# A change to a kernel

A Trainium2 kernel in raw Bass. Each change is traced through the code before it is run; then its result is given, and at the end why.

## The inputs

From the reference program:

~~~python
D_MODEL = 1024
BATCH = 1
SEQ = 512
DEPTH = 2
N_MEM = 256
HEAD_DIM = 64
ROPE_DIM = HEAD_DIM // 4
ROPE_THETA = 500000.0
RMS_EPS = 1e-6
N_TOK_HEADS = 12
N_MEM_HEADS = 4
MIX_WIDTH = (N_TOK_HEADS + N_MEM_HEADS) * HEAD_DIM
MEM_Q = N_MEM_HEADS * HEAD_DIM
D_FF = ((8 * D_MODEL // 3 + 255) // 256) * 256
Q_BLOCK = 128
DSA_KV_RANK = 128
DSA_NOPE = HEAD_DIM - ROPE_DIM
IDX_HEADS = 8
IDX_DIM = 64
DSA_TOPK_MAX = 256
DSA_COLS = [N_TOK_HEADS * HEAD_DIM, DSA_KV_RANK, ROPE_DIM,
            IDX_HEADS * IDX_DIM, IDX_DIM, IDX_HEADS, MEM_Q]
NSA_GROUPS = 2
NSA_HPG = N_TOK_HEADS // NSA_GROUPS
CMP_LEN = 32
CMP_STRIDE = 16
CMP_HIDDEN = 128
SLC_LEN = 64
SLC_TOP_MAX = 16
WIN = 512
NSA_Q_BLOCK = 64
FORCE_SCORE = 1e9
NSA_KV = NSA_GROUPS * HEAD_DIM
NSA_COLS = [N_TOK_HEADS * HEAD_DIM, NSA_KV, NSA_KV, NSA_KV, NSA_KV, NSA_KV, NSA_KV,
            N_TOK_HEADS * 3, MEM_Q]
N_A = (DEPTH + 1) // 2
N_B = DEPTH // 2
N_MIXERS = 2
N_GLA_LAYERS = (DEPTH + 1) // 2
def setup_inputs(seed=0):
    out = dict(first_inputs(seed))
    for name, value in second_inputs(seed + 1).items():
        if name != "x":
            out[name + "_2"] = value
    return out
def setup_inputs(seed=0):
    import zlib
    import numpy as np
    out = dict(_drawn_inputs(seed))
    spreads = {}
    factors = {'mem_norm': 8.0,
     'dsa_ckv_norm': 4.453,
     'nsa_cmp_pos_k': 64.0,
     'gla_b_gate_up_2': 8.0,
     'swa_sinks_2': 8.0,
     'ffn_norm': 3.913,
     'nsa_cmp_pos_v': 5.606,
     'nsa_cmp_k_w1': 4.038,
     'nsa_cmp_k_w2': 3.84}
    for name, (base, spread) in spreads.items():
        noise = np.random.default_rng([zlib.crc32(name.encode()), seed]).standard_normal(out[name].shape)
        drawn = base * np.exp(spread * noise) if base else spread * noise
        out[name] = __import__('jax').numpy.asarray(drawn.astype(out[name].dtype))
    for name, factor in factors.items():
        out[name] = (out[name] * factor).astype(out[name].dtype)
    return out
~~~

## The kernel

This version passes the check below. Parts that the changes do not touch are left out, as marked.

~~~python
import math
from contextlib import ExitStack
import numpy as np
import concourse.bass as bass
from concourse import mybir
F32 = mybir.dt.float32
F32R = mybir.dt.float32r
BF16 = mybir.dt.bfloat16
I32 = mybir.dt.int32
ALU = mybir.AluOpType
ACT = mybir.ActivationFunctionType
AX = mybir.AxisListType
P = 128
SEQ, D, N_MEM, DEPTH = 512, 1024, 256, 2
KT = D // P
TT = SEQ // P
# ... lines 17 to 24 left out
GLA_HEADS, GLA_CHUNK = 4, 64
N_CHUNK = SEQ // GLA_CHUNK
# ... lines 27 to 38 left out
GLA_STAGES = [("scores", 0), ("scores", 1), ("outputs", 0), ("scores", 2), ("sum", 0), ("outputs", 1), ("norm", 0), ("scores", 3),
              ("sum", 1), ("outputs", 2), ("norm", 1), ("sum", 2), ("outputs", 3), ("norm", 2), ("sum", 3), ("norm", 3)]
def inverse_of(job):
    return job.replace("sum", "inv")
def plan():
    jobs = [("memsum", 0)]
    for l in range(DEPTH):
        jobs += [(f"mk{l}.{j}", 1) for j in range(2)] + [(f"mv{l}", 2)]
        if l == 0:
            jobs += [("sum.attn0", 0)]
    jobs += [("ckv", 1), ("ckvsum", 0), ("kidx", 1), ("qidx0", 1), ("rope.kidx", 0)]
    for j in range(1, 4):
        jobs += [(f"qidx{j}", 1), (f"rope.qidx{j - 1}", 0)]
    jobs += [("widx", 1), ("rope.qidx3", 0), ("dsa_k", 1), ("dsa_v", 0), ("rope.dsa_k", 0)]
    jobs += [(f"q0.{j}", 1) for j in range(6)] + [(f"rope.q0.{j}", 0) for j in range(6)]
    jobs += [(f"qmem0.{j}", 1) for j in range(2)]
    for l in range(DEPTH):
        if l == 1:
            for s in ("kc", "vc"):
                jobs += [(f"{s}{g}", 1) for g in range(2)]
            jobs += [(f"ks{g}", 1) for g in range(2)] + [(f"kw{g}", 1) for g in range(2)]
            jobs += [("cmp_hk", 0), ("cmp_hv", 0)]
            jobs += [(f"rope.ks{g}", 0) for g in range(2)] + [(f"rope.kw{g}", 0) for g in range(2)]
            jobs += [("cmp_k", 0), ("cmp_v", 0)]
            jobs += [("q1.0", 1)]
            for j in range(1, 6):
                jobs += [(f"q1.{j}", 1), (f"rope.q1.{j - 1}", 0)]
            jobs += [("vsw.a", 0), ("vsw.b", 2), ("rope.q1.5", 0), ("gates", 1)]
            jobs += [(f"qmem1.{j}", 1) for j in range(2)]
        jobs += [(f"cat{l}.{j}", 0) for j in range(KT)]
        jobs += [(f"wo{l}.{j}", 1) for j in range(KT)]
        jobs += [(f"sum.ffn{l}", 0)]
        jobs += [(f"up{l}.{j}", 1) for j in range(2 * FT)]
        jobs += [(f"down{l}.{j}", 3) for j in range(KT)]
        jobs += [("sum.attn1" if l == 0 else "sum.final", 0)]
    jobs += [("sum.mixpre0", 0), ("glr", 1)]
    jobs += [(f"gk{h}", 1) for h in range(4)] + [(f"gq{h}", 1) for h in range(4)]
    for h in range(4):
# ... lines 77 to 83 stand in the diff
            jobs += [("sum.mixpre1", 0)] + [(f"sq{j}", 1) for j in range(KT)] + [(f"sk{g}", 1) for g in range(2)] + [("sv", 1)]
            jobs += [(f"scat.{j}", 0) for j in range(KT)]
        jobs += [(f"mix{l}.{j}", 1) for j in range(KT)]
        jobs += [(f"sum.mixpost{l}", 0), (f"sum.mlppre{l}", 0)]
        for half in range(2):
            jobs += [(f"mup{l}{half}.{j}", 1) for j in range(HALF_FT)]
            jobs += [(f"mdown{l}{half}.{j}", 2) for j in range(KT)]
        jobs += [(f"sum.mlppost{l}", 0)]
    return [j for job in jobs for j in ([job, (inverse_of(job[0]), 0)] if "sum" in job[0] and "gosum" not in job[0] else [job])]
JOBS = plan()
JOB, CHUNK, SMALL = {}, {}, {}
_chunks = _small = 0
for _n, (_name, _c) in enumerate(JOBS):
    JOB[_name], CHUNK[_name], SMALL[_name] = _n, _chunks, _small
    _chunks += _c
    _small += _c == 0
N_CHUNKS = _chunks
ROOTS = [name for name, _ in JOBS if "sum" in name]
BURSTS = ["mixpre0", "mlppre0", "mixpre1", "mlppre1"]
FIRST = {"mem0": "mk0.0", "mem1": "mk1.0", "attn0": "mk1.0", "ffn0": "up0.0", "attn1": "kc0", "ffn1": "up1.0", "mixpre0": "glr",
         "mlppre0": "mup00.0", "mixpre1": "sq0", "mlppre1": "mup10.0"}
SUMS = ["mem", "attn0", "ffn0", "attn1", "ffn1", "final", "mixpre0", "mixpost0", "mlppre0", "mlppost0",
        "mixpre1", "mixpost1", "mlppre1", "mlppost1"]
SUMMED = ["mixpost0", "mlppost0", "mixpost1", "mlppost1"]
NORMS = ["mem0", "mem1", "attn0", "ffn0", "attn1", "ffn1", "mixpre0", "mlppre0", "mixpre1", "mlppre1"]
UNITS = [("dsa", 48), ("mem0", 16), ("nsa0", 54), ("nsa1", 54), ("mem1", 16), ("swa0", 32), ("swa1", 32)]
UNIT0 = {n: sum(c for _, c in UNITS[:k]) for k, (n, _) in enumerate(UNITS)}
STAGED = {"dsa": 0, "mem0": 12, "nsa0": 16, "nsa1": 22, "mem1": 28, "swa0": 32, "swa1": 40}
PER_PAIR = {n: 18 if n.startswith("nsa") else 8 for n, _ in UNITS}
STREAMS = [[("dsa", 6, 0), ("mem0", 1, 0), ("mem0", 1, 1)],
           [("nsa0", 3, 0), ("nsa1", 3, 0), ("mem1", 1, 0), ("mem1", 1, 1)],
           [("swa0", 4, 0), ("swa1", 4, 0)]]
def attention_unit(kind, u):
    if kind.startswith("nsa"):
        hh, r = divmod(u, 9)
        return (hh, (r - 1) // 2, 1 + (r - 1) % 2) if r else (hh, 0, 0)
    return u // 4, u % 4, 1
# ... lines 121 to 130 left out
        per = PER_PAIR[kind]
# ... lines 132 to 148 left out
def program(nc, A):
    with ExitStack() as ctx:
        def sb(name, shape, dt=F32, where=ctx):
            return where.enter_context(nc.sbuf_tensor(name, shape, dt))
        def sem(name):
            return ctx.enter_context(nc.semaphore(name))
# ... lines 155 to 243 left out
        with ExitStack() as s:
            gq = sb("gq", [P, 4, SEQ], where=s)
            gk = sb("gk", [P, 4, SEQ], where=s)
            gv = sb("gv", [P, TT, D], where=s)
            gsilu = sb("gsilu", [P, KT, SEQ], where=s)
            gla_mask = sb("gla_mask", [P, P], I32, s)
            k_inv = sb("k_inv", [P, 4, SEQ], where=s)
            decay = sb("decay", [P, 4, N_CHUNK], where=s)
            with ExitStack() as s2:
                glr = sb("glr", [P, SEQ], where=s2)
                w_gate = sb("w_gate", [16, 4 * P], where=s2)
                g_ab = sb("g_ab", [P, SEQ], where=s2)
                g_la = sb("g_la", [P, SEQ], where=s2)
                g_cum = sb("g_cum", [P, SEQ], where=s2)
                g_exp = sb("g_exp", [P, SEQ], where=s2)
                g_inv = sb("g_inv", [P, SEQ], where=s2)
                g_end = sb("g_end", [P, SEQ], where=s2)
                g_reset = sb("g_reset", [P, SEQ], where=s2)
            k_endT = sb("k_endT", [P, 2, TT, P], where=s)
            state = sb("state", [P, 2, N_CHUNK, 2 * P], where=s)
            attT = sb("attT", [P, 2, TT, P], where=s)
            g_o = [gk, k_inv]
        with ExitStack() as s:
            sq_q = sb("sq_q", [P, KT, SEQ], where=s)
            sk = sb("sk", [P, 2, SEQ], where=s)
            sv = sb("sv", [P, TT, P], where=s)
            sv_b = sb("sv_b", [1, P], where=s)
            one_row = sb("one_row", [1, P], where=s)
            k_swa = [sb(f"k_swa_{part}", [P, 2, SEQ], F32R, s) for part in ("hi", "lo")]
            q_swa = sb("q_swa", [P, 2 * SWA_PAIRS, SEQ], F32R, s)
            q_stage2 = sb("q_stage2", [P, 2, SEQ], F32R, s)
            rawmax = sb("rawmax", [P, 9], where=s)
            sinkexp = sb("sinkexp", [P, 9], where=s)
            o_tok2 = sb("o_tok2", [P, TT, D], where=s)
        with ExitStack() as s:
            mact_hi = sb("mact_hi", [P, HALF_FT, SEQ], F32R, s)
            mact_lo = sb("mact_lo", [P, HALF_FT, SEQ], F32R, s)
            m = sb("m", [P, KT, SEQ], where=s)
# ... lines 282 to 287 stand in the diff
        hi_ready, lo_ready = sem("hi_ready"), sem("lo_ready")
        chunks_used = sem("chunks_used")
        small_done = sem("small_done")
        evacuated = [sem(f"evacuated{b}") for b in range(2)]
        consts_made = sem("consts_made")
        sq_done, sq_added = sem("sq_done"), sem("sq_added")
        h_made, h_rounded = sem("h_made"), sem("h_rounded")
        h_ready = [sem("h_ready_even"), sem("h_ready_odd")]
        diag_ready = sem("diag_ready")
        act_made, act_rounded, act_ready = sem("act_made"), sem("act_rounded"), sem("act_ready")
        x_normed, m_scaled = sem("x_normed"), sem("m_scaled")
        x_added = [sem("x_added_even"), sem("x_added_odd")]
        ckv_normed, roped = sem("ckv_normed"), sem("roped")
        idx_ready, idx_relu, idx_added, idx_chain = sem("idx_ready"), sem("idx_relu"), sem("idx_added"), sem("idx_chain")
        dsa_masked = sem("dsa_masked")
        q_staged, pos0_staged = sem("q_staged"), sem("pos0_staged")
        q_rounded, q_split, k_rounded, k_split = sem("q_rounded"), sem("q_split"), sem("k_rounded"), sem("k_split")
        scores_ready, max_ready, probs_ready = sem("scores_ready"), sem("max_ready"), sem("probs_ready")
        transposed, pv_done, o_done = sem("transposed"), sem("pv_done"), sem("o_done")
        probT_ready = [sem("probT_ready0"), sem("probT_ready1")]
        rawmax_ready, sum_ready, rinv_ready, sink_ready = sem("rawmax_ready"), sem("sum_ready"), sem("rinv_ready"), sem("sink_ready")
        oscale_ready = sem("oscale_ready")
        cat_rounded = sem("cat_rounded")
# ... lines 311 to 317 stand in the diff
        relu_done, stored = sem("relu_done"), sem("stored")
        def col(name, k=0):
            n = GAINS.index(name) * KT + k if name in GAINS else len(GAINS) * KT + EXTRA.index(name)
            return cols[:, n:n + 1]
        def wait_evacuated(eng, name, later=0):
            n = JOB[name]
            eng.wait_ge(evacuated[n % 2], n // 2 + 1 + later)
        def wait_product(eng, name, later=0):
            chunks = dict(JOBS)[name]
            if chunks:
                eng.wait_ge(chunks_used, CHUNK[name] + chunks + later)
            else:
                eng.wait_ge(small_done, SMALL[name] + 1)
        def of(name):
            return bank[JOB[name] % 2]
        ROPES = ["kidx"] + [f"qidx{j}" for j in range(4)] + ["dsa_k"] + [f"q0.{j}" for j in range(6)] + \
                [f"{s}{g}" for s in ("ks", "kw") for g in range(2)] + [f"q1.{j}" for j in range(6)]
        def rope_tile(name):
            if name == "kidx":
                return kidx[:, :], kidx[:, :], rope_t0
            if name.startswith("qidx"):
                t = qidx[:, int(name[4]), :]
                return t, t, rope_t0
            if name == "dsa_k":
                return dsa_k[:, :], dsa_k[:, :], rope_t0
            if name.startswith("q0."):
                t = q0[:, int(name[3]), :]
                return t, t, rope_t0
            if name.startswith("q1."):
                return q1[:, int(name[3]), :], q1r[:, int(name[3]) % 2, :], rope_t1
            t = k_raw[:, 2 * (name[1] == "w") + int(name[2]), :]
            return t, t, rope_t1
        def output_of(kind):
            return {"dsa": o_tok0, "mem0": o_tok0, "nsa0": o_tok1, "nsa1": o_tok1, "mem1": o_tok1}.get(kind, o_tok2)
        def split_queries(kind):
            return {"dsa": (q_dsa, 0, 0), "nsa0": (q_nsa, 0, 6), "nsa1": (q_nsa, 6, 6), "swa0": (q_swa, 0, 12), "swa1": (q_swa, 8, 12)}[kind]
        def staged(kind):
# ... lines 355 to 362 left out
        def _(sp):
            def load(t, per=0, i=0):
                if per or t >= RAW:
                    sp.wait_ge(lo_ready, t - RAW + 1 + per * i)
                src = A["weights"][t] if not per else \
                    A["weights"][bass.ds(i * per + t, 1)].rearrange("a p n -> p (a n)")
                sp.dma_start(w_raw[:, t % RAW, :], src).then_inc(raw_loaded[t % RAW], 16)
# ... lines 370 to 378 left out
        def _(pool):
# ... lines 380 to 394 left out
            def stage(hh, kind, pair, u, i):
# ... lines 396 to 399 left out
                if kind.startswith("mem"):
                    wait_evacuated(pool, f"q{kind}.{pair}")
                    src = (qmem0 if kind == "mem0" else qmem1)[rows, pair, :]
                    nc.gpsimd.tensor_copy(q_plain[rows, :], src).then_inc(q_staged, 1)
                    return
                if kind.startswith("nsa"):
                    src = q1[rows, bass.ds(i + 3 * int(kind[3]), 1), :].rearrange("p a n -> p (a n)")
                    nc.gpsimd.tensor_copy(q_pos0[rows, :], src).then_inc(pos0_staged, 1)
                    pool.wait_ge(pos0_staged, 6 * int(kind[3]) + hh + 1 + 2 * i)
                q, head, _ = split_queries(kind)
                src = q[:, bass.ds(head + hh + 2 * i, 1), :].rearrange("p a n -> p (a n)")
                nc.gpsimd.tensor_copy(staged(kind)[:, hh, :], src).then_inc(q_staged, 1)
# ... lines 412 to 414 left out
            def add_sink(kind, pair, u, i):
# ... lines 416 to 418 left out
                nc.gpsimd.tensor_tensor(oscale[:, s4:s4 + 1], psum_p[:, s4:s4 + 1], sinkexp[:, s4:s4 + 1], ALU.add).then_inc(sum_ready, 1)
# ... lines 420 to 432 left out
            def add_normed(name):
                b = SUMMED.index(name)
                for k in range(1, KT, 2):
                    pool.wait_ge(m_scaled, KT * b + k + 1)
                    nc.gpsimd.tensor_tensor(x[:, k, :], x[:, k, :], tmp[:, k % 2, :], ALU.add).then_inc(x_added[1], 1)
# ... lines 438 to 467 left out
        def _(pe):
            def bank_free(n, per=0, i=0):
                if per or n >= 2:
                    pe.wait_ge(evacuated[n % 2], n // 2 + per // 2 * i)
# ... lines 472 to 484 left out
            def column_tile(name, hs=(h_hi, h_lo), n=SEQ, last=True, norm=None, cat=None):
                t = CHUNK[name]
                bank_free(JOB[name])
# ... lines 488 to 497 left out
            def token_tiles(name, chunks, tiles, hs=(h_hi, h_lo)):
                t = CHUNK[name]
                assert t % RING < RING - 1
                bank_free(JOB[name])
# ... lines 502 to 508 left out
                r.then_inc(*((chunks_used, 2) if chunks else (small_done, 1)))
            def token_tile(name, hs=(h_hi, h_lo), tiles=TT, width=P, bias=None):
                t = CHUNK[name]
                bank_free(JOB[name])
# ... lines 513 to 525 left out
            def sum_of(job, sources, n=SEQ, inverse=True):
                bank_free(JOB[job])
                for a in range(n // P):
                    for c, src in enumerate(sources):
                        r = nc.tensor.matmul(of(job)[:, a:a + 1], src[:, a * P:(a + 1) * P], ones[:, 0:1],
                                             start=c == 0, stop=c == len(sources) - 1)
                r.then_inc(small_done, 1)
                if inverse:
                    inverse_roots(job, n)
            def inverse_roots(job, n=SEQ):
                job = inverse_of(job)
                bank_free(JOB[job])
                pe.wait_ge(diag_ready, ROOTS.index(job.replace("inv", "sum")) + 1)
                nc.tensor.matmul(of(job)[:, 0:n], ones[:, :], diag[:, 0:n], start=True, stop=True).then_inc(small_done, 1)
            def sum_squares(name, n=SEQ):
                b = 9 * SUMS.index(name)
                if name in BURSTS:
                    job = f"sum.{name}"
                    bank_free(JOB[job])
# ... lines 545 to 552 left out
                    r.then_inc(small_done, 1)
# ... lines 554 to 557 left out
            def rope(name):
                job = f"rope.{name}"
                bank_free(JOB[job])
                wait_evacuated(pe, name)
                nc.tensor.matmul(of(job)[:, :], perm[:, :], rope_tile(name)[0], start=True, stop=True).then_inc(small_done, 1)
# ... lines 563 to 570 left out
            def scores(kind, pair, u, i):
# ... lines 572 to 633 left out
            def attention_begin(at):
                for u in range(4):
                    scores(*at(u))
                for u in range(2):
                    transposes(*at(u))
            def pair_of_heads(per, at):
                for u in range(per):
                    if at(u + 4):
                        scores(*at(u + 4))
# ... lines 643 to 645 left out
            def concat(prefix, kind, units):
                o_tok = output_of(kind)
                pe.wait_ge(o_done, 2 + units)
                for j in range(KT):
                    name = f"{prefix}.{j}"
                    bank_free(JOB[name])
                    for a in range(TT):
                        r = nc.tensor.transpose(of(name)[:, a * P:(a + 1) * P], o_tok[:, a, j * P:(j + 1) * P], ident[:, :])
                    r.then_inc(small_done, 1)
            def up(prefix, tiles, norm):
                n0, t0 = JOB[f"{prefix}.0"], CHUNK[f"{prefix}.0"]
                with pe.Fori(0, tiles // 4) as i:
                    for u in range(4):
                        bank_free(n0 + u, 4, i)
                        chunk_ready(t0 + u, 4, i)
                        for k in range(KT):
                            r = three(bank[(n0 + u) % 2][:, :], slot(t0 + u, k), (h_hi[:, k, :], h_lo[:, k, :]), k == 0, k == KT - 1,
                                      norm=None if u else (norm, k))
                        r.then_inc(chunks_used, 1)
            def down(prefix, hi, lo, tiles, per_tile, step, before):
                n0, t0 = JOB[f"{prefix}.0"], CHUNK[f"{prefix}.0"]
                with pe.Fori(0, KT // step) as i:
                    for j in range(step):
                        bank_free(n0 + j, step, i)
                        for c in range(per_tile):
# ... lines 671 to 673 left out
                            for k in range(ks_):
# ... lines 675 to 677 left out
                                r = three(bank[(n0 + j) % 2][:, :], slot(t, k), (hi[:, f, :], lo[:, f, :]), f == 0, f == tiles - 1)
# ... lines 679 to 703 left out
            bank_free(JOB["dsa_v"])
            for a in range(TT):
                r = nc.tensor.matmul(of("dsa_v")[:, a * HD:(a + 1) * HD], ckv_n[:, a * P:(a + 1) * P], w_uv[:, :], start=True, stop=True)
            r.then_inc(small_done, 1)
# ... lines 708 to 728 left out
            for l in range(DEPTH):
                if l == 1:
# ... lines 731 to 733 left out
                    for c, name in enumerate(("cmp_hk", "cmp_hv")):
                        bank_free(JOB[name])
# ... lines 736 to 740 left out
                        r.then_inc(small_done, 1)
# ... lines 742 to 744 left out
                    bank_free(JOB["cmp_k"])
                    wait_evacuated(pe, "cmp_hk")
                    nc.tensor.matmul(of("cmp_k")[:, 0:2 * N_CMP], cmp_w2k[:, :], cmp_hk[:, :], start=True, stop=True).then_inc(small_done, 1)
                    bank_free(JOB["cmp_v"])
# ... lines 749 to 752 left out
                    r.then_inc(small_done, 1)
# ... lines 754 to 766 left out
                    for j in range(2):
                        wait_evacuated(pe, f"qmem1.{j}")
                    pe.wait_ge(q_split, 24)
                    pe.wait_ge(k_split, 5)
                    attention_stream(pe, STREAMS[1], attention_begin, pair_of_heads)
                concat(f"cat{l}", f"mem{l}", UNIT0[f"mem{l}"] + 16)
                for j in range(KT):
                    column_tile(f"wo{l}.{j}", cat=None if j else f"cat{l}")
                sum_squares(f"ffn{l}")
                up(f"up{l}", 2 * FT, f"ffn{l}")
                down(f"down{l}", act_hi, act_lo, FT, 3, 4, FT * l)
                sum_squares("attn1" if l == 0 else "final")
            sum_squares("mixpre0")
            column_tile("glr", norm="mixpre0")
            for h in range(4):
                column_tile(f"gk{h}")
            for h in range(4):
                column_tile(f"gq{h}")
            pe.wait_ge(gla_in, 32)
            for h in range(4):
                bank_free(JOB[f"gz{h}"])
                wait_evacuated(pe, "glr")
                nc.tensor.matmul(of(f"gz{h}")[:, :], w_gate[:, h * P:(h + 1) * P], glr[0:16, :], start=True, stop=True).then_inc(small_done, 1)
                token_tiles(f"gv{h}.a", 0, (0, 1))
                token_tiles(f"gv{h}.b", 2, (2, 3))
            for j in range(KT):
                column_tile(f"gg{j}")
            def gla_scores(h):
                name = f"gket{h}"
                bank_free(JOB[name])
                for a in range(TT):
                    r = nc.tensor.transpose(of(name)[:, a * P:(a + 1) * P], gk[:, h, a * P:(a + 1) * P], ident[:, :])
                r.then_inc(small_done, 1)
                name = f"gatt{h}"
                bank_free(JOB[name])
                for a in range(TT):
                    r = nc.tensor.matmul(of(name)[:, a * P:(a + 1) * P], k_inv[:, h, a * P:(a + 1) * P], gq[:, h, a * P:(a + 1) * P],
# ... lines 804 to 818 stand in the diff
                    for a in range(TT):
                        c0 = h * 2 * P + j * P
                        r = nc.tensor.matmul(of(name)[:, a * P:(a + 1) * P], gv[:, a, c0:c0 + P], attT[:, h % 2, a, :], start=True, stop=False)
                        for n in (2 * a, 2 * a + 1):
                            if n:
                                r = nc.tensor.matmul(of(name)[:, n * GLA_CHUNK:(n + 1) * GLA_CHUNK], state[:, h % 2, n, j * P:(j + 1) * P],
                                                     gq[:, h, n * GLA_CHUNK:(n + 1) * GLA_CHUNK], start=False, stop=n % 2 == 1)
                    r.then_inc(small_done, 1)
            def gla_sum(h):
                for j in range(2):
                    wait_evacuated(pe, f"go{h}.{j}")
                sum_of(f"gosum{h}", [sq[:, j, :] for j in range(2)], inverse=False)
            pe.wait_ge(g_gated, 12)
            for stage, h in GLA_STAGES:
                if stage == "scores":
                    gla_scores(h)
                elif stage == "outputs":
                    gla_outputs(h)
                elif stage == "sum":
                    gla_sum(h)
                else:
                    inverse_roots(f"gosum{h}")
            for l in range(DEPTH):
                if l == 1:
                    sum_squares("mixpre1")
                    for j in range(KT):
                        column_tile(f"sq{j}", norm=None if j else "mixpre1")
                    for g in range(2):
                        column_tile(f"sk{g}")
                    pe.wait_ge(swa_in, 16)
                    token_tile("sv", bias=sv_b[0:1, :])
                    for name in ("sk0", "sk1", "sv"):
                        wait_evacuated(pe, name)
                    pe.wait_ge(q_split, 40)
                    pe.wait_ge(k_split, 7)
                    attention_stream(pe, STREAMS[2], attention_begin, pair_of_heads)
                    concat("scat", "swa1", UNIT0["swa1"] + 32)
# ... lines 856 to 864 left out
        def _(act):
# ... lines 866 to 880 left out
            def move(name, out, src=None, func=ACT.Copy, **how):
                product(name)
                nc.scalar.activation(out, of(name)[:, 0:SEQ] if src is None else src, func, **how).then_inc(evacuated[JOB[name] % 2], 1)
            def square(k, name, src, n=SEQ, ready=None, later=0):
# ... lines 885 to 889 left out
                nc.scalar.activation(sq[:, k % 2, 0:n], src, ACT.Square).then_inc(sq_done, 1)
            def deviation(job, n=SEQ, scale=1.0):
                product(job)
                if job[4:] in BURSTS:
                    for a in range(TT):
                        r = nc.scalar.activation(root[:, a:a + 1], burst_bank[a][:, 0:1], ACT.Sqrt, bias=eps[:, 0:1])
                    r.then_inc(evacuated[JOB[job] % 2], 1)
                    return
                nc.scalar.activation(root[:, 0:n // P], of(job)[:, 0:n // P], ACT.Sqrt, scale=scale, bias=eps[:, 0:1]).then_inc(evacuated[JOB[job] % 2], 1)
# ... lines 899 to 962 left out
            def up_gated(l):
                n0, t0 = JOB[f"up{l}.0"], CHUNK[f"up{l}.0"]
                def body(i, ahead):
                    for f in range(2):
# ... lines 967 to 972 left out
                        nc.scalar.activation(sq[:, f, :], bank[b % 2][:, :], ACT.Silu).then_inc(evacuated[b % 2], 1)
# ... lines 974 to 977 left out
            def up_relu(l, half):
                t0, n0 = CHUNK[f"mup{l}{half}.0"], JOB[f"mup{l}{half}.0"]
                c0 = 2 * FT + HALF_FT * (2 * l + half)
                def body(i, ahead):
                    for f in range(4):
# ... lines 983 to 985 left out
                        nc.scalar.activation(sq[:, f % 2, :], bank[(n0 + f) % 2][:, :], ACT.Relu).then_inc(relu_done, 1)
# ... lines 987 to 989 left out
            def down(prefix, per_tile, step, name, dst):
                t0, n0 = CHUNK[f"{prefix}.0"], JOB[f"{prefix}.0"]
                def body(i, ahead):
                    for j in range(step):
                        for c in range(per_tile):
                            ahead(j * per_tile + c)
                        if name:
                            act.wait_ge(evacuated[(n0 + j) % 2], (n0 + j) // 2 + 1 + step // 2 * i)
# ... lines 998 to 1004 left out
            for dst, src in ((cols[:, :], A["cols"]), (ident[:, :], A["ident"]), (perm[:, :], A["perm"]), (rope_c[:, :], A["rope_c"]),
                             (rope_s[:, :], A["rope_s"]), (masks[:, :], A["masks"]),
                             (w_uk[:, :], A["w_uk"]), (w_uv[:, :], A["w_uv"]), (sinks[:, :], A["sinks"])):
                act.dma_start(dst, src).then_inc(consts_in, 16)
# ... lines 1009 to 1030 left out
            nc.scalar.activation(sq[:, 0, :], of("ckv")[:, :], ACT.Square, scale=math.sqrt(D // RANK) if math.sqrt(D // RANK).is_integer() else 1.0).then_inc(evacuated[JOB["ckv"] % 2], 1)
# ... lines 1032 to 1054 left out
            for l in range(DEPTH):
                if l == 1:
# ... lines 1057 to 1079 left out
                    r.then_inc(evacuated[JOB["cmp_v"] % 2], 1)
# ... lines 1081 to 1120 left out
            for h in range(4):
# ... lines 1122 to 1129 left out
                name = f"gv{h}.a"
                move(name, gv[:, 0:2, 2 * h * P:(2 * h + 2) * P], of(name)[:, :].rearrange("p (a n) -> p a n", a=2))
# ... lines 1132 to 1135 left out
                act.wait_ge(g_diffed, h + 1)
                nc.scalar.activation(g_end[:, :], g_end[:, :], ACT.Exp, scale=1.0 / GATE_NORM).then_inc(g_exped, 1)
                name = f"gv{h}.b"
                move(name, gv[:, 2:4, 2 * h * P:(2 * h + 2) * P], of(name)[:, :].rearrange("p (a n) -> p a n", a=2))
            for j in range(KT):
                move(f"gg{j}", gsilu[:, j, :], func=ACT.Silu)
            for stage, h in GLA_STAGES:
                if stage == "scores":
                    name = f"gket{h}"
                    move(name, k_endT[:, h % 2, :, :], of(name)[:, :].rearrange("p (a n) -> p a n", a=TT))
                elif stage == "outputs":
                    for j in range(2):
# ... lines 1148 to 1152 left out
                        nc.scalar.activation(sq[:, j, :], of(name)[:, :], ACT.Square).then_inc(evacuated[JOB[name] % 2], 1)
# ... lines 1154 to 1197 left out
        def _(dve):
            steps = [0]
            def step(ins):
                steps[0] += 1
                ins.then_inc(dve_step, 1)
# ... lines 1203 to 1205 left out
            def add_square(k, name, n=SEQ, per=0, i=0):
# ... lines 1207 to 1209 left out
                nc.vector.tensor_tensor(sqacc[:, 0:n], sqacc[:, 0:n], sq[:, k % 2, 0:n], ALU.add).then_inc(sq_added, 1)
            def roots_on_diagonal(job, n=SEQ):
# ... lines 1212 to 1214 left out
                nc.vector.scalar_tensor_tensor(diag[:, 0:n].rearrange("p (a n) -> p a n", a=a), ident[:, :].unsqueeze(1).to_broadcast([P, a, P]),
                                               float(D), inv_root[:, 0:a].unsqueeze(2).to_broadcast([P, a, P]), ALU.mult, ALU.mult).then_inc(diag_ready, 1)
# ... lines 1217 to 1220 left out
            def release(job):
                dve.sem_inc(evacuated[JOB[inverse_of(job)] % 2], 1)
            def norm(name, src, hi, lo, rstd, n=SEQ):
                b = NORMS.index(name)
                def whole(k):
                    if k >= 4:
                        dve.wait_ge(h_ready[k % 2], KT // 2 * b + k // 2 - 1)
                    nc.vector.scalar_tensor_tensor(norm_tile(k)[:, 0:n], src[:, k, :], col(name, k), rstd, ALU.mult, ALU.mult).then_inc(h_made, 1)
# ... lines 1229 to 1241 left out
            def rope(name):
# ... lines 1243 to 1246 left out
                nc.vector.tensor_tensor(t[:, 0, :], raw, rope_c[:, :], ALU.mult).then_inc(dve_step, 1)
# ... lines 1248 to 1250 left out
                nc.vector.tensor_tensor(t[:, 1, :], of(job)[:, :], rope_s[:, :], ALU.mult).then_inc(evacuated[JOB[job] % 2], 1)
                dve.wait_ge(dve_step, steps[0])
                wait_evacuated(dve, job)
                nc.vector.tensor_tensor(out, t[:, 0, :], t[:, 1, :], ALU.add).then_inc(roped, 1)
            def index_mask(qt):
                n = (qt + 1) * P
                if qt:
# ... lines 1258 to 1261 left out
                    for h in range(IDX_HEADS):
# ... lines 1263 to 1266 left out
                        nc.vector.scalar_tensor_tensor(score[:, 0:n], relu_l[:, c % 2, 0:n], widx[:, qt, h:h + 1], score[:, 0:n],
                                                       ALU.mult, ALU.add).then_inc(idx_added, 1)
                    dve.wait_ge(idx_added, qt * IDX_HEADS)
            def index_top(qt):
                n = (qt + 1) * P
                if qt:
# ... lines 1273 to 1275 left out
                    nc.vector.tensor_scalar(dsa_mask[:, qt, 0:n], score[:, 0:n], -2e38, NEG, ALU.is_gt, ALU.mult).then_inc(dsa_masked, 1)
# ... lines 1277 to 1285 left out
            def maximum(kind, pair, u, i):
# ... lines 1287 to 1290 left out
                if compressed(kind, u):
                    src = score_bank[bank_of(kind, u)][:, 0:P].rearrange("p (a c) -> p a c", a=TT)
                    r0 = 2 * (6 * group + u // 9)
                    nc.vector.tensor_reduce(c_max[:, :, 0], src, AX.X, ALU.max).then_inc(rawmax_ready, 1)
# ... lines 1295 to 1297 left out
                    nc.vector.tensor_tensor(c_shift[:, :, :], src, c_max[:, :, :].to_broadcast([P, TT, 32]), ALU.subtract).then_inc(max_ready, 1)
                    return
                src = score_bank[bank_of(kind, u)][:, 0:P * len(key_tiles(kind, qt, br))]
                if kind.startswith("swa"):
                    r0 = 24 + g - UNIT0["swa0"]
                    nc.vector.tensor_reduce(rawmax[:, s4:s4 + 1], src, AX.X, ALU.max, negate=True).then_inc(rawmax_ready, 1)
# ... lines 1304 to 1306 left out
                else:
                    nc.vector.tensor_reduce(nmax[:, s4:s4 + 1], src, AX.X, ALU.max, negate=True).then_inc(max_ready, 1)
# ... lines 1309 to 1315 left out
            def output(kind, pair, u, i):
# ... lines 1317 to 1328 left out
                if compressed(kind, u):
# ... lines 1330 to 1336 left out
                    nc.vector.tensor_tensor(c_scale[:, :, :], c_scale[:, :, :], gates[:, :, gate], ALU.mult).then_inc(oscale_ready, 1)
                    dve.wait_ge(oscale_ready, 2 * r2 + 2 + 20 * i)
                    nc.vector.tensor_tensor(o_tok[:, :, of_head], out[:, 0:TT * HD].rearrange("p (a n) -> p a n", a=TT),
                                            c_scale[:, :, :].to_broadcast([P, TT, HD]), ALU.mult).then_inc(o_done, 1)
# ... lines 1341 to 1351 left out
                else:
                    factor = oscale[:, s4:s4 + 1]
                    if br == 1:
# ... lines 1355 to 1358 left out
                        nc.vector.tensor_tensor(oscale[:, s4:s4 + 2], rinv[:, s4:s4 + 2], gates[:, qt, gate2], ALU.mult).then_inc(oscale_ready, 1)
                        dve.wait_ge(oscale_ready, 2 * r2 + 2 + 20 * i)
                dve.wait_ge(pv_done, g + 3 + per * i)
                if nsa:
                    dve.wait_ge(o_done, g + 2 + per * i)
                    nc.vector.scalar_tensor_tensor(o_tok[:, qt, of_head], out[:, 0:HD], factor, o_tok[:, qt, of_head], ALU.mult, ALU.add).then_inc(o_done, 1)
                else:
                    nc.vector.tensor_scalar(o_tok[:, qt, of_head], out[:, 0:HD], factor, None, ALU.mult).then_inc(o_done, 1)
# ... lines 1367 to 1378 left out
            def concat(prefix, n):
                for j in range(KT):
                    name = f"{prefix}.{j}"
                    dve.wait_ge(cat_rounded, KT * n + j + 1)
                    nc.vector.tensor_tensor(h_lo[:, j, :], of(name)[:, :], h_hi[:, j, :].bitcast(F32), ALU.subtract).then_inc(evacuated[JOB[name] % 2], 1)
            def up_gated(l):
                n0, t0 = JOB[f"up{l}.0"], CHUNK[f"up{l}.0"]
                with dve.Fori(0, FT // 2) as i:
                    for f in range(2):
# ... lines 1388 to 1390 left out
                        dve.wait_ge(evacuated[(b - 1) % 2], (b - 1) // 2 + 1 + 2 * i)
                        nc.vector.tensor_tensor(tmp[:, f, :], sq[:, f, :], bank[b % 2][:, :], ALU.mult).then_inc(act_made, 1)
                        dve.wait_ge(act_made, c + 1 + 2 * i)
                        dve.sem_inc(evacuated[b % 2], 1)
# ... lines 1395 to 1398 left out
            def up_relu(l, half):
                n0, t0 = JOB[f"mup{l}{half}.0"], CHUNK[f"mup{l}{half}.0"]
                c0, r0 = 2 * FT + HALF_FT * (2 * l + half), HALF_FT * (2 * l + half)
                with dve.Fori(0, HALF_FT // 4) as i:
                    for f in range(4):
                        b = n0 + f
                        dve.wait_ge(relu_done, r0 + f + 1 + 4 * i)
                        nc.vector.tensor_tensor(tmp[:, f % 2, :], sq[:, f % 2, :], bank[b % 2][:, :], ALU.mult).then_inc(act_made, 1)
                        dve.wait_ge(act_made, c0 + f + 1 + 4 * i)
                        dve.sem_inc(evacuated[b % 2], 1)
# ... lines 1409 to 1412 left out
            def down(prefix, per_tile, step_, name, dst, add):
# ... lines 1414 to 1416 left out
                with dve.Fori(0, KT // step_) as i:
                    for j in range(step_):
                        b = bank[(n0 + j) % 2][:, :]
                        d = dst[:, bass.ds(step_ * i + j, 1), :].rearrange("p a n -> p (a n)")
                        dve.wait_ge(chunks_used, t0 + (j + 1) * per_tile + step_ * per_tile * i)
                        ins = nc.vector.tensor_tensor(d, d, b, ALU.add) if add else nc.vector.tensor_copy(d, b)
                        ins.then_inc(evacuated[(n0 + j) % 2], 1)
# ... lines 1424 to 1432 left out
            nc.vector.tensor_scalar(nsinks[:, :], sinks[:, :], -1.0, None, ALU.mult).then_inc(consts_made, 1)
# ... lines 1434 to 1446 left out
            nc.vector.scalar_tensor_tensor(ckv_n[:, :], ckv[:, :], col("ckv"), rstd, ALU.mult, ALU.mult).then_inc(ckv_normed, 1)
# ... lines 1448 to 1467 left out
            for l in range(DEPTH):
                if l == 1:
# ... lines 1470 to 1476 left out
                    for c, s_ in enumerate("kv"):
                        for g in range(2):
                            name = f"{s_}c{g}"
                            wait_product(dve, name)
                            src = of(name)
                            for half in range(2):
                                rows = slice(HD * half, HD * half + HD)
                                tok = src[rows, half:half + 16 * (N_CMP - 1) + 2 * (CMP_PAIRS - 1) + 1]
# ... lines 1485 to 1487 left out
                                ins = nc.vector.tensor_tensor(out, win, pos, ALU.add)
                                ins.then_inc(cmp_built, 1)
                            dve.wait_ge(cmp_built, 4 * c + 2 * g + 2)
                            dve.sem_inc(evacuated[JOB[name] % 2], 1)
# ... lines 1492 to 1505 left out
                for j in range(KT):
                    name = f"wo{l}.{j}"
                    wait_product(dve, name)
                    nc.vector.tensor_tensor(x[:, j, :], x[:, j, :], of(name)[:, :], ALU.add).then_inc(evacuated[JOB[name] % 2], 1)
                    add_square(j, f"ffn{l}")
                norm(f"ffn{l}", x, h_hi, h_lo, inverse(f"sum.ffn{l}"))
                release(f"sum.ffn{l}")
                up_gated(l)
                down(f"down{l}", 3, 4, "attn1" if l == 0 else "final", x, True)
            rstd = inverse("sum.final")
            for k in range(KT):
                nc.vector.scalar_tensor_tensor(x[:, k, :], x[:, k, :], col("final", k), rstd, ALU.mult, ALU.mult).then_inc(x_normed, 1)
            dve.wait_ge(x_normed, KT)
            release("sum.final")
            norm("mixpre0", x, h_hi, h_lo, inverse("sum.mixpre0"))
            release("sum.mixpre0")
            step(nc.vector.memset(g_reset[:, :], 1.0))
            step(nc.vector.memset(g_reset[:, :].rearrange("p (n c) -> p n c", c=GLA_CHUNK)[:, :, 0:1], 0.0))
            for h in range(4):
                name = f"gz{h}"
                dve.wait_ge(g_absed, h + 1)
                nc.vector.tensor_scalar(g_la[:, :], of(name)[:, :], col(f"gla_b{h}"), 0.0, ALU.add, ALU.min).then_inc(evacuated[JOB[name] % 2], 1)
                wait_evacuated(dve, name)
                dve.wait_ge(g_logged, h + 1)
                nc.vector.tensor_tensor(g_la[:, :], g_la[:, :], g_ab[:, :], ALU.subtract).then_inc(g_cummed, 1)
                dve.wait_ge(g_cummed, 2 * h + 1)
                nc.vector.tensor_tensor_scan(g_cum[:, :], g_reset[:, :], g_la[:, :], 0.0, ALU.mult, ALU.add).then_inc(g_cummed, 1)
                dve.wait_ge(g_cummed, 2 * h + 2)
                cum = g_cum[:, :].rearrange("p (n c) -> p n c", c=GLA_CHUNK)
                last = cum[:, :, GLA_CHUNK - 1:GLA_CHUNK].to_broadcast([P, N_CHUNK, GLA_CHUNK])
                nc.vector.tensor_tensor(g_end[:, :].rearrange("p (n c) -> p n c", c=GLA_CHUNK), last, cum, ALU.subtract).then_inc(g_diffed, 1)
                dve.wait_ge(g_exped, 3 * h + 2)
                wait_evacuated(dve, f"gq{h}")
                nc.vector.tensor_copy(decay[:, h, :], g_exp[:, :].rearrange("p (n c) -> p n c", c=GLA_CHUNK)[:, :, GLA_CHUNK - 1])
                nc.vector.scalar_tensor_tensor(gq[:, h, :], gq[:, h, :], float(P) ** -0.5, g_exp[:, :], ALU.mult, ALU.mult).then_inc(g_gated, 1)
                nc.vector.tensor_tensor(k_inv[:, h, :], gk[:, h, :], g_inv[:, :], ALU.mult).then_inc(g_gated, 1)
                dve.wait_ge(g_exped, 3 * h + 3)
                nc.vector.tensor_tensor(gk[:, h, :], gk[:, h, :], g_end[:, :], ALU.mult).then_inc(g_gated, 1)
            dve.wait_ge(g_gated, 12)
            dve.wait_ge(gla_in, 32)
            step(nc.vector.memset(attT[:, :, :, :], 0.0))
            def gla_scores(h):
                name = f"gatt{h}"
                wait_product(dve, name)
# ... lines 1550 to 1564 stand in the diff
                for j in range(2):
                    step(nc.vector.scalar_tensor_tensor(tmp[:, j, :], g_o[j][:, h, :], col(f"gla_n{j}"), rstd[:, :], ALU.mult, ALU.mult))
                    if j:
                        release(f"gosum{h}")
                    wait_evacuated(dve, f"gg{2 * h + j}")
                    nc.vector.tensor_tensor(tmp[:, j, :], tmp[:, j, :], gsilu[:, 2 * h + j, :], ALU.mult).then_inc(go_made, 1)
                for j in range(2):
                    k = 2 * h + j
                    dve.wait_ge(go_rounded, k + 1)
                    nc.vector.tensor_tensor(h_lo[:, k, :], tmp[:, j, :], h_hi[:, k, :].bitcast(F32), ALU.subtract).then_inc(go_split, 1)
            for stage, h in GLA_STAGES:
                if stage == "scores":
                    gla_scores(h)
                elif stage == "sum":
                    roots_on_diagonal(f"gosum{h}")
                elif stage == "norm":
                    gla_norm(h)
            for l in range(DEPTH):
                if l == 1:
                    rstd = inverse("sum.mixpre1")
                    nc.vector.memset(one_row[:, :], 1.0)
                    norm("mixpre1", x, h_hi, h_lo, rstd)
                    release("sum.mixpre1")
                    for j in range(KT):
                        name = f"sq{j}"
                        wait_product(dve, name)
                        nc.vector.tensor_scalar(sq_q[:, j, :], of(name)[:, :], col("swa_b_q", j), SCALE, ALU.add, ALU.mult).then_inc(evacuated[JOB[name] % 2], 1)
                        if j:
                            rest_of_queries("swa0", j - 1, sq_q[:, j - 1, :])
                    rest_of_queries("swa0", KT - 1, sq_q[:, KT - 1, :])
                    for g in range(2):
                        rest_of_keys(5 + g, sk[:, g, :], k_swa[0][:, g, :], k_swa[1][:, g, :])
                    attention_stream(dve, STREAMS[2], attention_begin, pair_of_heads)
                    concat("scat", 2)
                zero_sum(f"mixpost{l}")
                for j in range(KT):
                    name = f"mix{l}.{j}"
                    wait_product(dve, name)
                    if l == 0:
                        ins = nc.vector.tensor_copy(m[:, j, :], of(name)[:, :])
                    else:
                        ins = nc.vector.tensor_scalar(m[:, j, :], of(name)[:, :], col("swa_b_out", j), None, ALU.add)
                    ins.then_inc(evacuated[JOB[name] % 2], 1)
                    add_square(j, f"mixpost{l}")
                def add_normed(name):
                    rstd = inverse(f"sum.{name}")
                    b = SUMMED.index(name)
                    def scaled(k):
                        if b or k >= 2:
                            dve.wait_ge(x_added[k % 2], KT // 2 * b + k // 2)
                        nc.vector.scalar_tensor_tensor(tmp[:, k % 2, :], m[:, k, :], col(name, k), rstd, ALU.mult, ALU.mult).then_inc(m_scaled, 1)
                    scaled(0)
                    for k in range(0, KT, 2):
                        scaled(k + 1)
                        dve.wait_ge(m_scaled, KT * b + k + 1)
                        nc.vector.tensor_tensor(x[:, k, :], x[:, k, :], tmp[:, 0, :], ALU.add).then_inc(x_added[0], 1)
# ... lines 1621 to 1681 left out
def shape_constants():
# ... lines 1683 to 1699 left out
    same = (a[:, None] // GLA_CHUNK == a[None, :] // GLA_CHUNK) & (a[:, None] <= a[None, :])
    return {"ident": np.eye(P, dtype=np.float32), "perm": perm, "rope_c": c, "rope_s": s, "masks": masks, "gla_mask": same.astype(np.int32)}
def lay_out(v):
    f = {n: np.asarray(a) for n, a in v.items()}
    vec = {"final": f["final_norm"], "swa_b_out": f["swa_b_out_2"][0], "swa_b_q": f["swa_b_in_2"][0][0:D]}
    for l in range(DEPTH):
        for name, src in (("attn", "attn_norm"), ("ffn", "ffn_norm"), ("mem", "mem_norm"), ("mixpre", "ln_mix_pre_2"),
                          ("mixpost", "ln_mix_post_2"), ("mlppre", "ln_mlp_pre_2"), ("mlppost", "ln_mlp_post_2")):
            vec[f"{name}{l}"] = f[src][l]
    bk = f["swa_b_in_2"][0][D:D + 2 * HD].reshape(2, HD)
    columns = [vec[n].reshape(KT, P).T for n in GAINS] + [f["dsa_ckv_norm"][0][:, None], f["gla_b_gate_up_2"][0].reshape(4, P).T,
               f["gla_g_norm_2"][0].reshape(2, P).T] + [np.concatenate([b, b])[:, None] for b in bk]
# ... lines 1712 to 1731 left out
def build(nc, arrays):
    A = {n[3:]: nc.dram_tensor(n, a.shape, mybir.dt.from_np(a.dtype), kind="ExternalInput").ap() for n, a in arrays.items()}
    A["out"] = nc.dram_tensor("out", (KT, P, SEQ), F32, kind="ExternalOutput").ap()
# ... lines 1735 to 1743 left out
~~~

## The check

Each version is built for the chip and then run in the instruction-level simulator with its race detector on. The run must end, and the outputs must be finite and agree with the reference within bounds. A version can fail by a data race, a semaphore race, a deadlock, NaN or inf, wrong values, a read of memory that it has not written, or a refusal by the build. The simulator fills memory that was never written with NaN and refuses most reads of bytes that still belong to an earlier tile.

## Change 1, to the kernel above

~~~diff
--- before.py
+++ after.py
@@ -77,7 +77,7 @@
         jobs += [(f"gz{h}", 0), (f"gv{h}.a", 0), (f"gv{h}.b", 2)]
     jobs += [(f"gg{j}", 1) for j in range(KT)]
     for stage, h in GLA_STAGES:
-        jobs += {"scores": [(f"gket{h}", 0), (f"gatt{h}", 0)] + [(f"gds{h}.{n}", 0) for n in range(N_CHUNK - 1)],
+        jobs += {"scores": [(f"gket{h}", 0), (f"gatt{h}", 0), (f"gds{h}", 0)],
                  "outputs": [(f"go{h}.{j}", 0) for j in range(2)], "sum": [(f"gosum{h}", 0)], "norm": [(f"goinv{h}", 0)]}[stage]
     for l in range(DEPTH):
         if l == 1:
@@ -282,6 +282,8 @@
         bank = [ctx.enter_context(nc.psum_tensor(f"bank{b}", [P, SEQ], F32)) for b in range(8)]
         score_bank, probT_bank, o_bank = bank[2:4] + bank[0:2], bank[4:6], bank[6:8]
         burst_bank = bank[2:6]
+        def state_bank(n):
+            return bank[2 + n // 2][:, n % 2 * 2 * P:(n % 2 + 1) * 2 * P]
         consts_in, mem_in, x_in = sem("consts_in"), sem("mem_in"), sem("x_in")
         cmp_in, gla_in, swa_in = sem("cmp_in"), sem("gla_in"), sem("swa_in")
         raw_loaded = [sem(f"raw_loaded{b}") for b in range(RAW)]
@@ -311,7 +313,7 @@
         cmp_built, gelu_done = sem("cmp_built"), sem("gelu_done")
         g_absed, g_logged, g_cummed, g_exped, g_ended, g_gated = (sem("g_absed"), sem("g_logged"), sem("g_cummed"),
                                                                   sem("g_exped"), sem("g_ended"), sem("g_gated"))
-        g_diffed = sem("g_diffed")
+        g_diffed, gds_ready, state_made = sem("g_diffed"), sem("gds_ready"), sem("state_made")
         go_made, go_rounded, go_split = sem("go_made"), sem("go_rounded"), sem("go_split")
         std_ready = sem("std_ready")
         dve_step, act_step = sem("dve_step"), sem("act_step")
@@ -804,15 +806,15 @@
                                          start=True, stop=True)
                 r.then_inc(small_done, 1)
                 wait_evacuated(pe, f"gket{h}")
+                bank_free(JOB[f"gds{h}"])
                 for n in range(N_CHUNK - 1):
-                    name = f"gds{h}.{n}"
-                    bank_free(JOB[name])
                     o = GLA_CHUNK * (n % 2)
-                    nc.tensor.matmul(of(name)[:, 0:2 * P], k_endT[o:o + GLA_CHUNK, h % 2, n // 2, :],
-                                     gv[o:o + GLA_CHUNK, n // 2, h * 2 * P:(h + 1) * 2 * P], start=True, stop=True).then_inc(small_done, 1)
+                    nc.tensor.matmul(state_bank(n), k_endT[o:o + GLA_CHUNK, h % 2, n // 2, :],
+                                     gv[o:o + GLA_CHUNK, n // 2, h * 2 * P:(h + 1) * 2 * P], start=True, stop=True).then_inc(
+                                         gds_ready if n < N_CHUNK - 2 else small_done, 1)
             def gla_outputs(h):
                 wait_evacuated(pe, f"gatt{h}")
-                wait_evacuated(pe, f"gds{h}.{N_CHUNK - 2}")
+                wait_evacuated(pe, f"gds{h}")
                 for j in range(2):
                     name = f"go{h}.{j}"
                     bank_free(JOB[name])
@@ -1550,15 +1552,20 @@
                 nc.vector.copy_predicated(attT[:, h % 2, :, :], gla_mask[:, :].unsqueeze(1).to_broadcast([P, TT, P]),
                                           of(name)[:, :].rearrange("p (a n) -> p a n", a=TT)).then_inc(evacuated[JOB[name] % 2], 1)
                 for n in range(N_CHUNK - 1):
-                    name = f"gds{h}.{n}"
-                    wait_product(dve, name)
-                    src = of(name)[:, 0:2 * P]
+                    if n < N_CHUNK - 2:
+                        dve.wait_ge(gds_ready, (N_CHUNK - 2) * h + n + 1)
+                    else:
+                        wait_product(dve, f"gds{h}")
                     if n:
-                        wait_evacuated(dve, f"gds{h}.{n - 1}")
-                        ins = nc.vector.scalar_tensor_tensor(state[:, h % 2, n + 1, :], state[:, h % 2, n, :], decay[:, h, n:n + 1], src, ALU.mult, ALU.add)
+                        dve.wait_ge(state_made, (N_CHUNK - 2) * h + n)
+                        ins = nc.vector.scalar_tensor_tensor(state[:, h % 2, n + 1, :], state[:, h % 2, n, :], decay[:, h, n:n + 1], state_bank(n),
+                                                             ALU.mult, ALU.add)
                     else:
-                        ins = nc.vector.tensor_copy(state[:, h % 2, 1, :], src)
-                    ins.then_inc(evacuated[JOB[name] % 2], 1)
+                        ins = nc.vector.tensor_copy(state[:, h % 2, 1, :], state_bank(n))
+                    if n < N_CHUNK - 2:
+                        ins.then_inc(state_made, 1)
+                    else:
+                        ins.then_inc(evacuated[JOB[f"gds{h}"] % 2], 1)
             def gla_norm(h):
                 wait_product(dve, f"goinv{h}")
                 rstd = of(f"goinv{h}")
~~~

### Trace

1. The hunks in order.
   - `plan()`: seven small jobs `gds{h}.{n}` per head become one small job `gds{h}`. This touches `JOB` and `SMALL`.
   - Banks: `state_bank(n)` is new, a 256-column half of `bank[2 + n // 2]`. n = 0..6 gives bank 2 low, 2 high, 3 low, 3 high, 4 low, 4 high, 5 low.
   - Semaphores: `gds_ready` and `state_made` are new.
   - PE `gla_scores`: one `bank_free(JOB[f"gds{h}"])`, then seven matmuls into `state_bank(n)`. Six increment `gds_ready` and the last increments `small_done`.
   - PE `gla_outputs`: waits for `gds{h}` evacuated.
   - DVE `gla_scores`: waits on `gds_ready`, or on the product for n = 6. It chains on `state_made` and reads `state_bank(n)`. The last instruction increments `evacuated`.

2. Job numbering. Each head loses six jobs, an even number, so every later job keeps its parity and each `n // 2` drops by a whole number. All later values come from `JOB` and `SMALL`. "gds0" contains no "sum", so no inverse job is inserted. The job has 0 chunks, so `wait_product(dve, "gds0")` takes the branch `small_done >= SMALL + 1`. One `small_done` increment per job is what the last matmul gives (`gds_ready if n < N_CHUNK - 2 else small_done`). Numbering closes.

3. `evacuated` accounting. Let gket0 = J, gatt0 = J+1, gds0 = J+2, gket1 = J+3, gatt1 = J+4. Each job needs one increment: gket by ACT's `move`, gatt by `copy_predicated`, gds by `ins.then_inc(evacuated[JOB[f"gds{h}"] % 2], 1)` at n = 6. `bank_free(J+2)` waits for job J, so PE starts the gds matmuls only after gket0 is evacuated, and the increments of one parity stay in job order. No different increment can meet the wait.

4. `gds_ready` values. N_CHUNK = 512/64 = 8, so six increments per head. Head 0: n = 0 waits 1, n = 3 waits 4, n = 5 waits 6. Head 1: n = 0 waits 7. Head 3: n = 5 waits 6·3+6 = 24, the total. PE is the only source, and matmuls complete in program order according to the Trainium skill (TensorE page). This closes.

5. `state_made` values. n = 0..5 increment. At n = 1 of head 0 the wait is 1, at n = 6 it is 6, and at head 3, n = 6 it is 24. Each wait covers exactly the preceding state write, so `state[:, h % 2, n, :]` is complete before it is read. The final evacuation follows the wait for all six earlier reads. `gla_outputs` waiting on `gds{h}` therefore sees all seven states.

6. Does head h+1 overwrite banks 2 to 5 before head h is read? `bank_free(gatt1)` is for J+4 and waits for J+2, which is gds0; it precedes the gds1 matmuls. For head 2 the jobs between are gds1, go0.0, go0.1, and `bank_free(go0.1)` waits for gds1. For head 3 the jobs between begin with gds2, gosum0, go1.0, and `bank_free(go1.0)` waits for gds2. All close.

7. Do banks 2 to 5 still hold something another engine reads? `burst_bank = bank[2:6]` serves sum.mixpre0. ACT reads it in `deviation` before incrementing `evacuated`, and many later PE jobs wait beyond that. The next burst, mlppre0, comes after all four heads are evacuated. The printed GLA jobs otherwise use banks 0 and 1.

8. WAR on `state` and `k_endT`. Head 2 writes `state[:, 0]`, which outputs(0) read. PE issues scores(2) after outputs(0), and DVE has already waited for the product of gatt2, whose `small_done` value includes go0.0 and go0.1. ACT rewrites `k_endT[:, 0]` after product gket2, which comes after the last gds0 matmul in PE order. Both close.

9. Deadlock? PE in scores(0): gket0, gatt0, wait for ACT's evacuation of gket0, then seven matmuls with no wait among them. DVE follows `gatt0` and needs only those. Neither side waits on a later instruction of the other. This closes.

10. Operand rules. `state_bank(n)` is [128, 256] fp32, 1 KiB inside one 2 KiB bank, and no output crosses a bank. DVE takes one PSUM tensor input; `state` and `decay` are in SBUF starting at partition 0. `start=True` on the odd n clears the bits of the whole bank but no data, and the even half is already a finished sum. Values are safe.

11. Can DVE read a bank while PE writes it? On PE, n = 0 writes bank 2 columns 0:256 and increments `gds_ready` to 1; n = 1 follows with no wait and writes bank 2 columns 256:512. On DVE, n = 0 is `dve.wait_ge(gds_ready, 1)` and then `tensor_copy(state[:, h % 2, 1, :], state_bank(0))`, a read of bank 2 on all partitions. Nothing printed makes PE's n = 1 wait for that copy, nor the copy wait for `gds_ready` = 2. The bytes are disjoint, but the Trainium skill (PSUM page) says two engines on the same bank and quadrant collide even at disjoint columns, with `PSUM_COLLISION` and wrong read data.

12. Does timing or another wait close it? The copy is released exactly when matmul 0 completes, which is when matmul 1 is streaming, unless DVE is late. For head 0, DVE must first finish the `copy_predicated` of gatt0, so lateness can happen, but no semaphore guarantees it. The same pattern repeats at n = 2 with n = 3 in bank 3 and n = 4 with n = 5 in bank 4. n = 6 is alone in bank 5. In the earlier version, consecutive gds jobs alternated banks 0 and 1, and `bank_free` kept PE off a bank until it was evacuated.

13. A second hazard is PE against itself. Even n uses SBUF partitions 0:64 and odd n uses 64:128 (`o = GLA_CHUNK * (n % 2)`), so they are different row tiles. n = 0 and n = 1 now both target bank 2 back to back. The Trainium skill says different row tiles may not access the same bank at the same time and that software must order them. Before, they went to alternate banks. Here no wait stands between them.

14. Weighing. Counts, parity, reuse across heads, operand legality and values all close. What stays open is bank sharing: DVE's read of `state_bank(0)` against PE's write of `state_bank(1)` is unordered on every head and in three banks, with the row-tile pair beside it. The byte ranges are disjoint, so a purely byte-level detector would let it through; that is the main way to a pass. With bank conflicts counted as races, the first fault is in head 0 at bank 2.

Verdict before the run: it fails with a data race (chance of passing: 30 in 100).

### Result

The version failed with a data race.

~~~text
PsumBankConflict: PSUM bank conflict (core 0): PE WRITE(bank2) and the earlier PE WRITE(bank2) both use PSUM bank 2, partitions 0-31, and nothing orders them: the earlier instruction is PE instruction #7193 and engine PE is only synchronized with PE instructions through #7188. PSUM collision: two Tensor Engine matmuls from different row tiles (stationary operands at SBUF partitions 0 and 64, tiling mode 64x128) write the same PSUM bank quadrant (partitions 0-127 and 0-127) without ordering. The PE array runs different row tiles of one tiling mode concurrently; on trn2 this is NRT error 1004 (PSUM_COLLISION) at 4 or more fp32 columns per matmul and silently wrong sums at 1-2 columns.
Prior Instruction I-6706 :  PE Matmult wait:S[evacuated1]>=125 out=[dt.float32@bank2_set:[[512, 128], [1, 256]]] in=[dt.float32@gv_set:[[4096, 64], [1, 256]], dt.float32@k_endT_set:[[1024, 64], [1, 128]]] start_tensor_calc=True stop_tensor_calc=True tile_size=(64, 128) tile_position=(0, 0)  update:S[gds_ready]++1
Current Instruction I-6707 :  PE Matmult out=[dt.float32@bank2_set+256:[[512, 128], [1, 256]]] in=[dt.float32@gv_set+262144:[[4096, 64], [1, 256]], dt.float32@k_endT_set+65536:[[1024, 64], [1, 128]]] start_tensor_calc=True stop_tensor_calc=True tile_size=(64, 128) tile_position=(64, 0)  update:S[gds_ready]++1
~~~

## Trying a fix

Step 13 found it: I-6706 and I-6707 are head 0's n = 0 and n = 1, stationary operands at partitions 0 and 64, both in bank 2. Each product needs its own bank, which also cures step 11: banks 2 to 7, then `of(f"gds{h}")` for n = 6.

~~~diff
--- before.py
+++ after.py
@@ -283,6 +283,6 @@
         score_bank, probT_bank, o_bank = bank[2:4] + bank[0:2], bank[4:6], bank[6:8]
         burst_bank = bank[2:6]
-        def state_bank(n):
-            return bank[2 + n // 2][:, n % 2 * 2 * P:(n % 2 + 1) * 2 * P]
+        def state_bank(h, n):
+            return (bank[2 + n] if n < N_CHUNK - 2 else of(f"gds{h}"))[:, 0:2 * P]
         consts_in, mem_in, x_in = sem("consts_in"), sem("mem_in"), sem("x_in")
         cmp_in, gla_in, swa_in = sem("cmp_in"), sem("gla_in"), sem("swa_in")
@@ -810,5 +810,5 @@
                 for n in range(N_CHUNK - 1):
                     o = GLA_CHUNK * (n % 2)
-                    nc.tensor.matmul(state_bank(n), k_endT[o:o + GLA_CHUNK, h % 2, n // 2, :],
+                    nc.tensor.matmul(state_bank(h, n), k_endT[o:o + GLA_CHUNK, h % 2, n // 2, :],
                                      gv[o:o + GLA_CHUNK, n // 2, h * 2 * P:(h + 1) * 2 * P], start=True, stop=True).then_inc(
                                          gds_ready if n < N_CHUNK - 2 else small_done, 1)
@@ -1559,8 +1559,8 @@
                     if n:
                         dve.wait_ge(state_made, (N_CHUNK - 2) * h + n)
-                        ins = nc.vector.scalar_tensor_tensor(state[:, h % 2, n + 1, :], state[:, h % 2, n, :], decay[:, h, n:n + 1], state_bank(n),
+                        ins = nc.vector.scalar_tensor_tensor(state[:, h % 2, n + 1, :], state[:, h % 2, n, :], decay[:, h, n:n + 1], state_bank(h, n),
                                                              ALU.mult, ALU.add)
                     else:
-                        ins = nc.vector.tensor_copy(state[:, h % 2, 1, :], state_bank(n))
+                        ins = nc.vector.tensor_copy(state[:, h % 2, 1, :], state_bank(h, n))
                     if n < N_CHUNK - 2:
                         ins.then_inc(state_made, 1)
~~~

Seven products now have seven banks, so neither row tiles nor a DVE read and a PE write meet within a head. The n = 6 bank is the one `bank_free` already waits for; `bank_free` of a later job orders the next head. Counts stay as they were. Banks 6 and 7 are new to this phase: `concat` waits on `o_done` before it, and `gla_outputs` waits for `gds3` before the next attention. A left-out user of them, or a later hidden fault, is the remaining risk. Chance of passing: 86 in 100.

The patched version passed the check.

The run confirms that the separate banks pass; it was not run on a chip. The patch cures both hazards: within a head no two products share a bank. It adds no wait and keeps the change's single job per head; its price is banks 6 and 7. "Each product needs its own bank" is too strong: a bank can be reused behind a wait, as banks 0 and 1 were before the change.

## Why change 1 failed

Step 13's rule decides: matmuls from different row tiles of one tiling mode may not write the same PSUM bank quadrant at the same time, disjoint columns do not help, and software must order them. Before the change each product was its own job; neighbours alternated banks 0 and 1, and `bank_free(JOB[name])` waited for the bank's previous user. A chip would be harmed too, since the outputs are 256 columns wide.

The trace in hindsight. The forecast was right, but step 14 ranks another pair first. It puts "DVE's read of `state_bank(0)` against PE's write of `state_bank(1)`" ahead, with the row-tile pair only "beside it". The reported pair is PE against PE. Step 13 has that cause exactly and is the deciding step. Step 10 says for an odd n that "the even half is already a finished sum" and concludes "Values are safe". That does not hold: by step 13 nothing orders the two writes, so the even half may still be in the middle of its write, and step 14 should not have counted the values as closed.

The recount of steps 2 to 6 holds: six jobs fewer per head, 24 as the last `gds_ready` and `state_made` value, and J+7 and J+12 as the `bank_free` calls that cover gds1 and gds2.

The result answers step 14's doubt about a byte-level detector for two PE writes: their conflict is caught at disjoint columns. The message names only that pair and does not report the DVE and PE pair. The DVE and PE pair is real by step 11's rule, and the patched version lacks it because the seven products of a head use seven banks.

To carry over. When consecutive matmuls are repacked into column halves of one PSUM bank, check the start partitions of their stationary operands: different row tiles of one tiling mode that write the same bank quadrant need separate banks, or a wait or an explicit drain between the writes, even at disjoint columns. Check also that no other engine reads or writes one half while PE writes the other.
